# A change to a kernel

A Trainium2 kernel in raw Bass. Each change is traced through the code before it is run; then its result is given, and at the end why.

## The inputs

From the reference program:

~~~python
D_MODEL = 1024
BATCH = 1
SEQ = 512
DEPTH = 1
DEC_BATCH = 8
DEC_SEQ = 8
PAST_LEN = 2048
PAGE_SIZE = 128
HEAD_DIM = 64
A_WINDOWS = (128, 512, 2048)
A_DILATIONS = (1, 4, 16)
A_GROUPS = 3
A_HEADS_PER_GROUP = 4
A_HEADS = A_GROUPS * A_HEADS_PER_GROUP
A_OUT = A_HEADS_PER_GROUP * HEAD_DIM
B_HEADS = 8
B_OUT = B_HEADS * HEAD_DIM
Q_BLOCK = 128
ROPE_THETA = 10000.0
RMS_EPS = 1e-6
FORGET_BIAS = 2.0
N_EXPERT_GROUPS = 4
EXPERTS_PER_GROUP = 8
INNER_TOP_K = 2
EXPERT_HIDDEN = 256
IN_SPLITS = (A_HEADS * HEAD_DIM, A_HEADS * HEAD_DIM, A_HEADS * HEAD_DIM, B_OUT, B_OUT, B_OUT, B_HEADS, D_MODEL, D_MODEL)
IN_WIDTH = sum(IN_SPLITS)
kernel_name = 'hybrid_dilated_fox_hmoe_step'
~~~

The reference program's inputs, by name, type and shape:

~~~text
x_prompt: float32 [1, 512, 1024]
x_sample: float32 [8, 8, 1024]
cache_a1_kv: float32 [1, 8, 128, 2, 4, 64]
cache_a2_kv: float32 [1, 8, 512, 2, 4, 64]
cache_a3_kv: float32 [1, 8, 2048, 2, 4, 64]
cache_b_k: float32 [1, 160, 128, 8, 64]
cache_b_v: float32 [1, 160, 128, 8, 64]
cache_b_logf: float32 [1, 160, 128, 8]
page_table: int32 [8, 16]
c_prompt: float32 [1, 1024]
c_sample: float32 [8, 1024]
w_ada: float32 [1, 1024, 6144]
b_ada: float32 [1, 6144]
g_pre_mix: float32 [1, 1024]
g_post_mix: float32 [1, 1024]
g_pre_ffn: float32 [1, 1024]
g_post_ffn: float32 [1, 1024]
w_in: float32 [1, 1024, 5896]
b_f: float32 [1, 8]
w_pa: float32 [1, 256, 1024]
w_pb: float32 [1, 512, 1024]
w_o: float32 [1, 1024, 1024]
w_router_group: float32 [1, 1024, 4]
b_router_group: float32 [1, 4]
w_router_expert: float32 [1, 4, 1024, 8]
b_router_expert: float32 [1, 4, 8]
w_exp_gate: float32 [1, 4, 8, 1024, 256]
w_exp_up: float32 [1, 4, 8, 1024, 256]
w_exp_down: float32 [1, 4, 8, 256, 1024]
~~~

## The kernel

This version passes the check below. Parts that the changes do not touch are left out, as marked.

~~~python
import numpy as np
import concourse.bass as bass
from concourse import mybir
from concourse.alu_op_type import AluOpType as ALU
from contextlib import ExitStack
F32 = mybir.dt.float32
I32 = mybir.dt.int32
U32 = mybir.dt.uint32
ACT = mybir.ActivationFunctionType
AX = mybir.AxisListType.X
ds = bass.ds
P = 128
D = 1024
KD = D // P
# ... lines 15 to 17 left out
TILES = SEQ // P + 1
# ... lines 19 to 22 left out
HD = 64
# ... lines 24 to 29 left out
CH = 8
CW = QKV // CH
ADA = 6 * D // 512
# ... lines 33 to 35 left out
NEG = -1e30
WIN = (128, 512, 2048)
DIL = (1, 4, 16)
# ... lines 39 to 45 stand in the diff
RING = 4
class Link:
    def __init__(self, eng, sem):
        self.eng, self.sem, self.n, self.loop = eng, sem, 0, 0
    def __call__(self, ins):
        self.n += 1
        ins.then_inc(self.sem, 1)
        self.eng.wait_ge(self.sem, self.loop + self.n)
class Memory:
    def weights(self, b):
        u = (b + 2) % RING
        return self.w[:, u * EXPERT_W:(u + 1) * EXPERT_W]
def build(nc, I, O):
    with ExitStack() as ctx:
        m = Memory()
        m.sb = lambda name, shape, dt=F32: ctx.enter_context(nc.sbuf_tensor(name, shape, dt))
        m.ident = m.sb("ident", [P, P])
# ... lines 63 to 68 left out
        m.obT = m.sb("obT", [P, 4, NT])
        m.banks = [ctx.enter_context(nc.psum_tensor(f"bank{b}", [P, 512], F32)) for b in range(8)]
# ... lines 71 to 91 left out
        m.w_in = [ctx.enter_context(nc.semaphore(f"w_expert_in{u}")) for u in range(RING)]
        m.x1 = m.sb("x1", [P, TILES, D])
        m.wt = m.sb("weights", [P, TILES, TOPK])
        m.posy = m.sb("y_rows", [P, TILES, TOPK], I32)
        m.ownf = m.sb("owner_f", [1, OVER + 1])
        m.owni = m.sb("owner", [1, OVER + 1], I32)
# ... lines 98 to 100 left out
def constants():
# ... lines 102 to 106 left out
    half = HD // 2
# ... lines 108 to 138 left out
    before = ((pg // PAGES == col // PAGES) & (pg < col)).astype(np.float32)
# ... lines 140 to 154 left out
def spread_steps(m, terms, ready, freed):
    steps = [(slot, c0 + half, half, g, new) for slot, c0, g in terms for half in range(2) for new in range(2)]
    def tensor(nc, pe):
        for n, (slot, c, half, g, new) in enumerate(steps):
# ... lines 159 to 164 left out
    def vector(nc, dve):
        for n, (slot, c, half, g, new) in enumerate(steps):
# ... lines 167 to 172 left out
            else:
                nc.vector.scalar_tensor_tensor(out, src, 1.0 if slot == 0 else 0.0,
                                               g[0:rows, half * 512:half * 512 + 512],
                                               ALU.add, ALU.mult).then_inc(freed, 1)
# ... lines 177 to 181 left out
def phase_a(nc, I, O, m):
    with ExitStack() as ctx:
        sb = lambda name, shape, dt=F32: ctx.enter_context(nc.sbuf_tensor(name, shape, dt))
        used = []
        def sem(name):
            used.append(ctx.enter_context(nc.semaphore("a_" + name)))
            return used[-1]
        RING = 2
# ... lines 190 to 198 left out
        x = m.qkv[:, :, 0:D]
        sq = m.qkv[:, :, D:2 * D]
        t1 = brow[:, :, :].rearrange("p a n -> p (a n)")[:, 0:AW].rearrange("p (h e) -> p h e", e=HD // 2)
        t2 = brow[:, :, :].rearrange("p a n -> p (a n)")[:, AW:2 * AW].rearrange("p (h e) -> p h e", e=HD // 2)
        con, cond, rows_in, gain_in, bias_in, rope_in = [sem(n) for n in ("const", "cond", "rows", "gain", "bias", "rope")]
        chunk_in = [sem(f"chunk{b}") for b in range(RING)]
# ... lines 205 to 210 stand in the diff
        lg_in, lg_exp, lg_ln = sem("lg_in"), sem("lg_exp"), sem("lg_ln")
        block = ctx.enter_context(nc.Block(no_gpsimd_drain=True))
        last = TILES - 1
        assert CH == NSEQ
        m.finished = used
        ROPE_AFTER = 4
        assert ROPE_AFTER * CW >= 2 * AW
        spread_pe, spread_dve, SPREAD = spread_steps(m, [(0, 2, gain), (1, 0, None)], spread, spread_out)
        @block.sync
        def _(sp):
            sp.dma_start(ct[:], I["cond"]).then_inc(cond, 16)
            for n in range(ADA_A + CH):
                if n >= RING:
                    if n - RING < ADA_A:
                        sp.wait_ge(ada, n - RING + 1)
                    else:
                        sp.wait_ge(proj, TILES * (n - RING - ADA_A + 1))
                if n < ADA_A:
                    sp.dma_start(ring[:, n % RING, :], I["w_ada"][n]).then_inc(chunk_in[n % RING], 16)
                else:
                    sp.dma_start(ring[:, n % RING, 0:KD * CW], I["w_qkv"][n - ADA_A]).then_inc(chunk_in[n % RING], 16)
                    s = n - ADA_A
# ... lines 233 to 238 stand in the diff
                        sp.dma_start(m.mod[32 * j:32 * j + 32, 1:ADA // 4, :], I["b_ada"][j, 1:ADA // 4].partition_broadcast(32)).then_inc(bias_in, 16)
                    for i in range(TILES):
                        src = I["x_prompt"][i * P:(i + 1) * P, :] if i < last else I["x_sample"]
                        sp.dma_start(x[0:ROWS[i], i, :], src).then_inc(rows_in, 16)
                    sp.dma_start(m.sel[:], I["sel"]).then_inc(con, 16)
                    sp.dma_start(m.ident[:], I["ident"]).then_inc(con, 16)
# ... lines 245 to 250 stand in the diff
            for u in range(ADA_A):
                pe.wait_ge(chunk_in[u % RING], 16 * (u // RING + 1))
                for k in range(KD):
                    mm = nc.tensor.matmul(m.banks[u][32 * u:32 * u + 32, :], st[:, k, :], ring[:, u % RING, 512 * k:512 * k + 512],
                                          start=k == 0, stop=k == KD - 1)
# ... lines 256 to 259 left out
            for i in range(TILES):
                pe.wait_ge(row_h, i + 1)
                for b in range(2):
# ... lines 263 to 268 left out
                    mm.then_inc(turned, 1)
            pe.wait_ge(hT_d, TILES)
            pe.wait_ge(hT_a, TILES)
            with pe.Fori(0, CH // 2) as c2:
                for u in range(2):
                    pe.wait_ge(chunk_in[u], c2 * 16 + 16 * (ADA_A // RING + 1))
# ... lines 275 to 285 left out
        def _(act):
# ... lines 287 to 298 left out
            nc.scalar.activation(ssq[:, 2, :], ssq[:, 1, :], ACT.Exp, scale=-0.5).then_inc(rstd, 1)
            for i in range(TILES):
                act.wait_ge(turned, 2 * i + 2)
                nc.scalar.activation(m.hT[:, 4:8, i * P:i * P + ROWS[i]],
                                     m.banks[2 * (i % 2) + 1][:, :].rearrange("p (k r) -> p k r", r=P)[:, :, 0:ROWS[i]],
                                     ACT.Copy).then_inc(hT_a, 1)
            with act.Fori(0, CH) as c:
                for i in range(1, TILES, 2):
                    act.wait_ge(proj, c * TILES + i + 1)
                    nc.scalar.activation(m.qkv[:, i, ds(c * CW, CW)], m.banks[i][:, 0:CW], ACT.Copy).then_inc(out_a, 1)
            act.wait_ge(lg_in, 1)
            own(nc.scalar.activation(lt[:, 2, :], lt[:, 1, :], ACT.Exp, scale=-1.0))
# ... lines 311 to 316 stand in the diff
                nc.gpsimd.tensor_tensor(xi, xi, scale_of(m, i, 1)[0:ROWS[i]], ALU.add).then_inc(row_h, 1)
            pool.wait_ge(rope_in, 32)
            for n in range(2 * TILES):
# ... lines 320 to 328 left out
                nc.gpsimd.tensor_tensor(t2[0:ROWS[i]], z, sin, ALU.mult).then_inc(sin_part, 1)
# ... lines 330 to 335 left out
        def _(dve):
# ... lines 337 to 342 left out
            nc.vector.tensor_tensor(st[:], st[:], ct[:], ALU.mult).then_inc(silu, 1)
# ... lines 344 to 355 left out
            for i in range(TILES):
                xi = x[0:ROWS[i], i, :]
                nc.vector.scalar_tensor_tensor(xi, xi, ssq[0:ROWS[i], 2, i:i + 1], scale_of(m, i, 0)[0:ROWS[i]],
                                               ALU.mult, ALU.mult).then_inc(normed, 1)
            for i in range(TILES):
                dve.wait_ge(turned, 2 * i + 1)
# ... lines 362 to 369 left out
            def rotate(n):
# ... lines 371 to 377 left out
                nc.vector.tensor_tensor(t1[0:ROWS[i]], z, cos, ALU.mult).then_inc(cos_part, 1)
# ... lines 379 to 390 left out
            dve.wait_ge(out_d, 3 * (CH + 1))
            dve.wait_ge(out_a, 2 * (CH + 1))
# ... lines 393 to 402 left out
            nc.vector.scalar_tensor_tensor(m.logf[:, :, :].rearrange("p i h -> p (i h)"), lt[:, 0, :], 0.0, lt[:, 3, :],
                                           ALU.min, ALU.subtract).then_inc(dve_own, 1)
            dve.wait_ge(dve_own, own.n + 1)
            dve.wait_ge(dve_half, 2 * TILES)
def phase_b(nc, I, O, m):
    with ExitStack() as ctx:
        sb = lambda name, shape, dt=F32: ctx.enter_context(nc.sbuf_tensor(name, shape, dt))
        def sem(name):
            m.finished.append(ctx.enter_context(nc.semaphore("b_" + name)))
            return m.finished[-1]
# ... lines 413 to 416 left out
        WIDE = 3
        masks = m.obT[:, :, :].rearrange("p a n -> p (a n)")[:, 0:256 + 512 + 512]
        sbuf = sb("scores", [P, WIDE * 1280])
# ... lines 420 to 474 left out
        last = {rnd: max(u for u, t in enumerate(UNITS) if t["rnd"] == rnd) for rnd in range(6)}
# ... lines 476 to 491 left out
        piece_buf = [m.oaT[:, :, :].rearrange("p a n -> p (a n)")[:, 0:2 * 512],
                     m.obT[:, :, :].rearrange("p a n -> p (a n)")[:, 256 + 512 + 512:256 + 512 + 512 + 2 * 512]]
        chunks_before = {rnd: sum(k for r, k in AT_ROUND.items() if r < rnd) // 4 for rnd in range(6)}
        ordered, ORDER = ORDER, []
        for what, n in ordered:
            ORDER.append((what, n))
            if what == "scores" and UNITS[n]["rnd"] in AT_ROUND:
                rnd = UNITS[n]["rnd"]
# ... lines 500 to 506 stand in the diff
        qk_t, qk_ao, qk_do = sem("qk_turned"), sem("qk_act_out"), sem("qk_dve_out")
        scores, seg_out, mx, ex = sem("scores"), sem("seg_out"), sem("max"), sem("exp")
# ... lines 509 to 511 left out
        fin_t, fin_d, fin_a, dve_own = sem("out_turned"), sem("outT_dve"), sem("outT_act"), sem("dve_own")
        block = ctx.enter_context(nc.Block(no_gpsimd_drain=True))
        @block.sync
# ... lines 515 to 523 stand in the diff
                    sp.wait_ge(ada, n - 1)
                sp.dma_start(piece_buf[n % 2], I["w_ada"][c][:, part * 2 * 512:(part + 1) * 2 * 512]).then_inc(piece_in[n % 2], 16)
            piece(0)
            piece(1)
            n = 0
            for g in range(GROUPS):
                keep = min(WIN[g], SEQ) // P
                for part, col in ((0, KA), (1, VA)):
                    src = m.qkv[:, 4 - keep:4, col + g * AH * HD:col + (g + 1) * AH * HD]
                    dst = O[f"a{g + 1}_prompt"][:, part * AH * HD:(part + 1) * AH * HD].rearrange("(i p) n -> p i n", p=P)
                    sp.dma_start(dst, src).then_inc(stored, 16)
                    n += 1
                    for s in range(NSEQ):
                        sp.dma_start(O[f"a{g + 1}_sample"][s, BUFROWS[g] - DEC:BUFROWS[g], part * AH * HD:(part + 1) * AH * HD],
                                     m.qkv[s * DEC:(s + 1) * DEC, 4, col + g * AH * HD:col + (g + 1) * AH * HD]).then_inc(stored, 16)
                        n += 1
            for name, src in (("bk", m.qkv[:, :, KB:KB + BW]), ("bv", m.qkv[:, :, VB:VB + BW]), ("blogf", m.logf[:, :, :])):
                sp.dma_start(O[name + "_prompt"].rearrange("(i p) n -> p i n", p=P), src[:, 0:4, :]).then_inc(stored, 16)
                sp.dma_start(O[name + "_sample"], src[0:NS, 4, :]).then_inc(stored, 16)
                n += 2
            for x in range(2, len(PIECES)):
                piece(x)
            sp.wait_ge(stored, 16 * n)
        @block.gpsimd
# ... lines 548 to 554 stand in the diff
                t = UNITS[n]
                g, (b, w) = t["grp0"] + x, t["groups"][x]
                if g >= 2:
                    pe.wait_ge(pt_a if g % 2 else pt_d, g // 2)
                for y in range(w):
                    mm = nc.tensor.transpose(m.banks[3 + g % 2][:, y * P:(y + 1) * P],
                                             sbuf[:, t["at"] + (b + y) * P:t["at"] + (b + y + 1) * P], m.ident[:, :])
# ... lines 562 to 633 left out
        def _(act):
            act.wait_ge(zero, 1)
# ... lines 636 to 643 left out
            def result(n):
# ... lines 645 to 647 left out
                nc.scalar.activation(t["out"], m.banks[5 + n % 2][:, 0:HD], ACT.Copy, scale=den[:, 1, n:n + 1]).then_inc(o_out, 1)
            for what, n in ORDER:
                if what == "qk" and n % 2 == 0:
# ... lines 651 to 657 left out
                    nc.scalar.activation(dst, m.banks[7][:, :], ACT.Copy, scale=SCALE).then_inc(qk_ao, 1)
                elif what == "scores":
# ... lines 660 to 662 left out
                    nc.scalar.activation(s, s, ACT.Exp, bias=nmax[:, n:n + 1], accum_out=den[:, 0, n:n + 1]).then_inc(ex, 1)
                elif what == "values":
                    t = UNITS[n]
                    for x, (b, w) in enumerate(t["groups"]):
                        g = t["grp0"] + x
                        if g % 2:
# ... lines 669 to 671 left out
                            nc.scalar.activation(pt[:, g % 3, 0:w * P], m.banks[3 + g % 2][:, 0:w * P], ACT.Copy).then_inc(pt_a, 1)
# ... lines 673 to 675 left out
            for n, (c, dst, col) in enumerate(OUT_T):
                if n % 2:
                    act.wait_ge(fin_t, n + 1)
                    nc.scalar.activation(dst[:, c, 0:SEQ], m.banks[n % 2][:, :], ACT.Copy).then_inc(fin_a, 1)
            act.wait_ge(fin_a, len(OUT_T) // 2)
        @block.vector
        def _(dve):
            own = Link(dve, dve_own)
            dve.wait_ge(zero, 1)
# ... lines 685 to 695 left out
            for h in range(BH):
                dve.wait_ge(cum, h + 1)
                nc.vector.tensor_scalar(cb[:, h, :], m.banks[3 + h % 2][:, :], -1.0, None, ALU.mult).then_inc(cum_out, 1)
# ... lines 699 to 703 left out
            for what, n in ORDER:
# ... lines 705 to 717 left out
                    nc.vector.tensor_tensor(mod, m.banks[7][32 * (c % 4):32 * (c % 4) + 32, :], mod, ALU.add).then_inc(ada_out, 1)
                elif what == "scores":
# ... lines 720 to 727 stand in the diff
                        bias = cb[:, t["h"], 0:w] if t["kind"] == "b" else masks[:, end_mask[x] - w:end_mask[x]]
                        nc.vector.tensor_tensor(s, m.banks[bank][:, 0:w], bias, ALU.add).then_inc(seg_out, 1)
                    dve.wait_ge(seg_out, t["seg0"] + len(t["segs"]))
                    if t["kind"] == "b":
                        s = sbuf[:, t["at"] + t["width"] - P:t["at"] + t["width"]]
                        own(nc.vector.tensor_tensor(s, s, diag, ALU.add))
                    nc.vector.tensor_reduce(nmax[:, n:n + 1], sbuf[:, t["at"]:t["at"] + t["width"]], AX, ALU.max, negate=True).then_inc(mx, 1)
# ... lines 735 to 751 left out
def phase_c(nc, I, O, m):
# ... lines 753 to 756 left out
    R = NB + NA
# ... lines 758 to 761 left out
    with ExitStack() as ctx:
        sb = lambda name, shape, dt=F32: ctx.enter_context(nc.sbuf_tensor(name, shape, dt))
        sem = lambda name: ctx.enter_context(nc.semaphore("c_" + name))
# ... lines 765 to 803 left out
        turned, kt_d, kt_a, scored, new_scored, s_out = [sem(n) for n in ("turned", "t_dve", "t_act", "scored", "new_scored", "score_out")]
        cur, mx, ex, rd, v_used, pv_done, o_out = [sem(n) for n in ("now", "max", "exp", "recip", "v_used", "pv", "o_out")]
        scan, totals, pre, setup, dve_own, filled = [sem(n) for n in ("scan", "totals", "prefix", "setup", "dve_own", "filled")]
# ... lines 807 to 816 left out
        def at_least(eng, s, value):
            if not isinstance(value, int) or value > 0:
                eng.wait_ge(s, value)
        row = lambda t, s, n: t[ds(s * n, n)]
# ... lines 821 to 892 left out
        def _(pe):
# ... lines 894 to 918 left out
            def score_chunk(s, base, k):
                n = base + k
                c, x = k // 3, k % 3
                S = m.banks[c % 2]
# ... lines 923 to 1018 left out
        def _(act):
# ... lines 1020 to 1025 left out
            copy = lambda o, i: nc.scalar.activation(o, i, ACT.Copy)
# ... lines 1027 to 1046 left out
        def _(dve):
            own = Link(dve, dve_own)
            copy = lambda o, i: nc.vector.tensor_copy(o, i)
# ... lines 1050 to 1052 left out
            for h in range(BH):
                nc.vector.tensor_tensor_scan(cum[:, h, :], ones, by_head[:, h, :], 0.0, ALU.mult, ALU.add).then_inc(scan, 1)
# ... lines 1055 to 1059 left out
            nc.vector.tensor_copy(lfx.rearrange("p (h q) -> p h q", q=DEC),
                                  m.lfn[:, :].unsqueeze(2).to_broadcast([NS, BH, DEC])).then_inc(scan, 1)
            dve.wait_ge(totals, 2)
            own(nc.vector.tensor_copy(off, m.banks[6][:, 0:BH]))
            for h in range(BH):
                nc.vector.tensor_scalar(cum[:, h, :], cum[:, h, :], off[:, h:h + 1], -1.0, ALU.add, ALU.mult).then_inc(pre, 1)
            nc.vector.scalar_tensor_tensor(new_bias[:], m.banks[7][0:NB, 0:NS], -1.0, new_mask[0:NB, :], ALU.mult, ALU.add).then_inc(pre, 1)
            dve.wait_ge(pre, BH + 1)
            def scores(s, base):
# ... lines 1069 to 1074 left out
                nc.vector.tensor_tensor(sc[0:NB, PAST:PAST + DEC], m.banks[0][0:NB, 0:DEC],
                                        new_bias[:, ds(s * DEC, DEC)], ALU.add).then_inc(s_out, 1)
# ... lines 1077 to 1079 left out
                nc.vector.tensor_reduce(nm[:, 0:1], sc[:], AX, ALU.max, negate=True).then_inc(mx, 1)
            def add_bias(s, c):
# ... lines 1082 to 1085 left out
                S = m.banks[c % 2]
                cols = slice(512 * c, 512 * (c + 1))
                if c < 3:
                    nc.vector.tensor_tensor(sc[:, cols], S[0:R, :], bias[:, cols], ALU.add).then_inc(s_out, 1)
                else:
                    nc.vector.tensor_tensor(sc[0:NB, cols], S[0:NB, :], bias[0:NB, cols], ALU.add).then_inc(s_out, 1)
                    nc.vector.tensor_tensor(sc[NB:R, 512 * c:A_COLS], S[NB:R, 0:P], bias[NB:R, 512 * c:A_COLS], ALU.add).then_inc(s_out, 1)
            def values(v, base):
# ... lines 1094 to 1101 left out
                for rows, w in ((slice(0, NB), BW), (slice(NB, R), AH * HD)):
                    nc.vector.scalar_tensor_tensor(osb[rows, 0:w], m.banks[6][rows, 0:w], dn[rows, 1:2], own_mask[rows, 0:w],
                                                   ALU.mult, ALU.mult).then_inc(o_out, 1)
# ... lines 1105 to 1108 left out
def phase_d(nc, I, O, m):
    with ExitStack() as ctx:
        sb = lambda name, shape, dt=F32: ctx.enter_context(nc.sbuf_tensor(name, shape, dt))
        sem = lambda name: ctx.enter_context(nc.semaphore("d_" + name))
# ... lines 1113 to 1123 left out
        junk = sb("squares", [P, D])
# ... lines 1125 to 1138 left out
        t32 = m.mod[:, 0, 2 * P:2 * P + TILES * EXPERTS].rearrange("p (i e) -> p i e", e=EXPERTS)
        oh = junk[:, 0:3 * TILES * EXPERTS].rearrange("p (c i e) -> p c i e", c=3, i=TILES)
# ... lines 1141 to 1147 stand in the diff
        chunk_in = [sem(f"gates{n}") for n in range(4)]
        rank_in = sem("rank_consts")
        gain_in, pa_in, wo_in, x_in, con_in, zeroed, table_z, h2_out = [sem(n) for n in (
            "gains", "w_p", "w_o", "rows", "const", "zeros", "table_zero", "h2_out")]
        spread, spread_out, m_pe, m_act, m_y, m_dve = [sem(n) for n in ("spread", "spread_out", "merge", "sigmoid", "weighted", "mixed")]
        t_pe, t_d, t_a, wo_pe, wo_out, sq, rq, rs = [sem(n) for n in ("turned", "t_dve", "t_act", "w_o_out", "w_o_read", "squares", "mean", "rstd")]
        x_ok, hn, h_ok, lg_pe, lg_out = [sem(n) for n in ("residual", "scaled", "h2", "logits", "logits_out")]
        dve_own, act_own, ex_in, ex_out, oh_ok, rank_pe, pos_ok, placed = [sem(n) for n in (
# ... lines 1156 to 1171 left out
        def _(sp):
# ... lines 1173 to 1187 left out
            sp.dma_start(later[:], I["over_ids"]).then_inc(con_in, 16)
            sp.dma_start(rankc, I["rank_consts"]).then_inc(rank_in, 16)
            sp.wait_ge(zeroed, 1)
            sp.dma_start(m.table, zero[:]).then_inc(table_z, 16)
# ... lines 1192 to 1196 left out
            def expert_in(u):
                sp.dma_start(m.weights(u), I["w_exp"][u]).then_inc(m.w_in[u], 16)
# ... lines 1199 to 1211 left out
        def _(pe):
# ... lines 1213 to 1215 left out
            for what, half, i in ORDER:
                r = slice(i * P, i * P + ROWS[i])
                if what == "merge":
                    u = units
                    units += 1
                    for b in range(2):
                        if u:
                            pe.wait_ge(m_act, 2 * u - 1 + b)
                        pe.wait_ge(chunk_in[2 * half + b], 16)
# ... lines 1225 to 1276 left out
            for i in range(TILES + 1):
                out = m.banks[0][:, i * EXPERTS:(i + 1) * EXPERTS] if i < TILES else m.banks[1][:, 0:EXPERTS]
                upto = min(i + 1, TILES)
# ... lines 1280 to 1341 left out
        def _(dve):
# ... lines 1343 to 1350 left out
            for what, half, i in ORDER:
# ... lines 1352 to 1380 left out
                nc.vector.tensor_scalar(ss[rows, i, 3:4], ss[rows, i, 0:1], 1.0 / D, EPS, ALU.mult, ALU.add).then_inc(rq, 1)
                dve.wait_ge(rs, 2 * i + 1)
                for h in range(2):
                    c = slice(h * 512, h * 512 + 512)
                    nc.vector.scalar_tensor_tensor(mix[rows, i, c], m.banks[6 + h][rows, :], ss[rows, i, 6:7],
                                                   scale_of(m, i, 2)[rows, c], ALU.mult, ALU.mult).then_inc(wo_out, 1)
# ... lines 1387 to 1390 left out
                nc.vector.tensor_scalar(ss[rows, i, 3:4], ss[rows, i, 2:3], 1.0 / D, EPS, ALU.mult, ALU.add).then_inc(rq, 1)
                dve.wait_ge(rs, 2 * i + 2)
                nc.vector.scalar_tensor_tensor(mix[rows, i, :], m.x1[rows, i, :], ss[rows, i, 7:8], scale_of(m, i, 0)[rows],
                                               ALU.mult, ALU.mult).then_inc(hn, 1)
# ... lines 1395 to 1443 left out
            n_e, more, upto, base = (cnt[:, k, :] for k in range(4))
# ... lines 1445 to 1450 left out
            for c in range(TOPK):
# ... lines 1452 to 1463 left out
                own(V.tensor_tensor(blk, blk, z, ALU.mult))
                own(V.tensor_tensor(blk, blk, e, ALU.add))
                own(V.scalar_tensor_tensor(rank, q, -float(SLOTS), rank, ALU.mult, ALU.add))
                own(V.scalar_tensor_tensor(f[:, 12, :], rank, float(BLOCKS), blk, ALU.mult, ALU.add))
                own(V.scalar_tensor_tensor(f[:, 13, :], blk, float(SLOTS), rank, ALU.mult, ALU.add))
# ... lines 1469 to 1477 stand in the diff
def phase_e(nc, I, O, m):
    with ExitStack() as ctx:
        sb = lambda name, shape, dt=F32: ctx.enter_context(nc.sbuf_tensor(name, shape, dt))
        sem = lambda name: ctx.enter_context(nc.semaphore("e_" + name))
        DOWN = 2 * HID * KD
        tab = sb("slot_rows", [SLOTS, BLOCKS], I32)
        idx = sb("row_now", [SLOTS, 2, 1], I32)
# ... lines 1485 to 1496 stand in the diff
        xw = sem("more_w")
        block = ctx.enter_context(nc.Block(no_gpsimd_drain=True))
        def at_least(eng, s, value):
            if not isinstance(value, int) or value > 0:
                eng.wait_ge(s, value)
        class Turn:
            def __init__(self, i, off):
                self.n, self.p, self.u = i * RING + off, off % 2, off % RING
                self.two_back = i * RING + off - 1
                self.half, self.round = i * (RING // 2) + off // 2, i + off // RING
        class Single:
            def __init__(self, j):
                self.n = self.half = self.round = self.two_back = j
                self.p = self.u = 0
        def gather(pool, s, t, col):
            b, p = t.n, t.p
            at_least(pool, s["turned"], t.two_back)
            nc.gpsimd.tensor_copy(idx[:, p, :], tab[:, ds(col, 1)]).then_inc(s["idx"], 1)
            pool.wait_ge(s["idx"], 2 * b + 1)
            nc.gpsimd.tensor_tensor(pad[:, 0, :], tab[:, 0:1], tab[:, 0:1], ALU.add).then_inc(s["idx"], 1)
            pool.indirect_dma_start(out=hg[:, p, :], out_offset=None, in_=m.h2,
                                    in_offset=bass.IndirectOffsetOnAxis(ap=idx[:, p, :], axis=0)).then_inc(s[f"gathered{p}"], 16)
        def turn(pe, s, t):
            b, p = t.n, t.p
# ... lines 1521 to 1526 stand in the diff
            mm.then_inc(s["turned"], 1)
        def gate_up(pe, s, t, arrived):
            b, p, u = t.n, t.p, t.u
            pe.wait_ge(s["tT_dve"], b + 1)
            pe.wait_ge(s["tT_act"], b + 1)
# ... lines 1532 to 1555 stand in the diff
            eng.wait_ge(s["turned"], b + 1)
            at_least(eng, s["gu"], b)
            copy(hgT[:, 4 * x:4 * x + 4, :], m.banks[x][:, 0:4 * SLOTS].rearrange("p (k r) -> p k r", r=SLOTS)).then_inc(s[name], 1)
        def act_exp(s, act, t):
# ... lines 1560 to 1566 stand in the diff
            dve.wait_ge(s["exp"], b + 1)
# ... lines 1568 to 1590 stand in the diff
            for u in range(RING):
                at(0, u)
            with eng.Fori(1, EXPERTS // RING) as i:
                for u in range(RING):
# ... lines 1595 to 1597 left out
        def further(eng, body, after=None):
            n = eng.value_load(m.owni[0:1, OVER:OVER + 1], min_val=0, max_val=OVER)
            with eng.If(n > 0):
                with eng.Fori(0, n) as j:
# ... lines 1602 to 1607 stand in the diff
            with sp.Fori(0, EXPERTS // RING - 1) as i:
                for u in range(RING):
                    t = Turn(i, u)
# ... lines 1611 to 1626 stand in the diff
            for u in range(RING):
                gather(pool, S, Turn(0, u), u)
            with pool.Fori(1, EXPERTS // RING) as i:
                for u in range(RING):
                    gather(pool, S, Turn(i, u), i * RING + u)
# ... lines 1632 to 1642 stand in the diff
                if before:
                    gate_up(pe, S, before, win[before.u])
                if third:
                    turn_act(pe, S, third)
                if t:
                    turn(pe, S, t)
                if third:
                    down(pe, S, third)
# ... lines 1651 to 1657 stand in the diff
                down(pe, X, t)
            further(pe, body)
        @block.scalar
        def _(act):
            copy = lambda o, i: nc.scalar.activation(o, i, ACT.Copy)
            def step(t, before, third):
                if before:
                    act_exp(S, act, before)
# ... lines 1666 to 1678 stand in the diff
            copy = lambda o, i: nc.vector.tensor_copy(o, i)
            own, more_own = Link(dve, S["dve_own"]), Link(dve, X["dve_own"])
            def step(t, before, third):
                if third:
                    actT_out(S, dve, third)
                if t:
# ... lines 1685 to 1699 stand in the diff
        sb = lambda name, shape, dt=F32: ctx.enter_context(nc.sbuf_tensor(name, shape, dt))
        sem = lambda name: ctx.enter_context(nc.semaphore("f_" + name))
        got = m.w[:, 0:TOPK * TILES * D].rearrange("p (c i n) -> p c i n", c=TOPK, i=TILES)
        gain = sb("gain_ffn", [P, D])
        junk = sb("f_squares", [P, D])
        ss = sb("f_sums", [P, 4, TILES])
        gain_in, spread, spread_out, picked, summed, sq, rq, rs, done, stored, dve_own, act_own = [sem(n) for n in (
            "gain", "spread", "spread_out", "picked", "summed", "squares", "mean", "rstd", "rows_done", "stored", "dve_own", "act_own")]
# ... lines 1708 to 1711 left out
        def _(sp):
            sp.dma_start(gain[:], I["g_post_ffn"].partition_broadcast(P)).then_inc(gain_in, 16)
            for i in range(TILES):
                sp.wait_ge(done, i + 1)
                dst = O["y_prompt"][i * P:(i + 1) * P, :] if i < TILES - 1 else O["y_sample"]
                sp.dma_start(dst, m.x1[0:ROWS[i], i, :]).then_inc(stored, 16)
            sp.wait_ge(stored, 16 * TILES)
            sp.wait_ge(m.s_keep, 16 * GROUPS * NSEQ)
        @block.gpsimd
        def _(pool):
            for i in range(TILES):
                for c in range(TOPK):
                    pool.indirect_dma_start(out=got[0:ROWS[i], c, i, :], out_offset=None, in_=m.y,
                                            in_offset=bass.IndirectOffsetOnAxis(ap=m.posy[0:ROWS[i], i, c:c + 1], axis=0)).then_inc(each[i], 16)
# ... lines 1726 to 1729 left out
        def _(act):
            own = Link(act, act_own)
            for i in range(TILES):
# ... lines 1733 to 1738 left out
                nc.scalar.activation(ss[r, 3, i:i + 1], ss[r, 2, i:i + 1], ACT.Exp, scale=-0.5).then_inc(rs, 1)
        @block.vector
        def _(dve):
# ... lines 1742 to 1751 left out
            for i in range(TILES + 1):
                if i < TILES:
# ... lines 1754 to 1756 left out
                    nc.vector.scalar_tensor_tensor(got[r, 0, i, :], got[r, 1, i, :], m.wt[r, i, 1:2], got[r, 0, i, :],
                                                   ALU.mult, ALU.add).then_inc(summed, 1)
                if i >= 1:
                    finish(i - 1)
                if i < TILES:
                    dve.wait_ge(sq, i + 1)
                    nc.vector.tensor_scalar(ss[r, 1, i:i + 1], ss[r, 0, i:i + 1], 1.0 / D, EPS, ALU.mult, ALU.add).then_inc(rq, 1)
def kernel(**inputs):
# ... lines 1765 to 1768 left out
    def tiles(w, parts):
        k, n = w.shape
        w = w.reshape(k // P, P, parts, n // parts)
        return c(w.transpose(2, 1, 0, 3)).reshape(parts, P, -1)
    cond = np.zeros((32, D), np.float32)
    cond[0], cond[1:1 + NSEQ] = a["c_prompt"][0], a["c_sample"]
# ... lines 1775 to 1782 stand in the diff
        "cond": cond.reshape(32, KD, P).transpose(2, 1, 0),
        "w_ada": tiles(a["w_ada"][0], ADA),
        "b_ada": a["b_ada"][0].reshape(ADA // 4, 4, 512).transpose(1, 0, 2),
        "w_qkv": tiles(w_in[:, :QKV], CH), "w_gates": tiles(gates, 4), "b_f": a["b_f"][0],
# ... lines 1787 to 1807 left out
    arrays, I, O = {}, {}, {}
    for name, arr in ins.items():
        arrays["in_" + name] = arr = c(arr)
        I[name] = nc.dram_tensor("in_" + name, arr.shape, mybir.dt.from_np(arr.dtype), kind="ExternalInput").ap()
# ... lines 1812 to 1826 left out
~~~

## The check

Each version is built for the chip and then run in the instruction-level simulator with its race detector on. The run must end, and the outputs must be finite and agree with the reference within bounds. A version can fail by a data race, a semaphore race, a deadlock, NaN or inf, wrong values, a read of memory that it has not written, or a refusal by the build. The simulator fills memory that was never written with NaN and refuses most reads of bytes that still belong to an earlier tile.

## Change 1, to the kernel above

~~~diff
--- before.py
+++ after.py
@@ -39,7 +39,7 @@
 BUFROWS = [min(w, PAST) for w in WIN]
 NG, NE, TOPK, HID = 4, 8, 2, 256
 EXPERTS = NG * NE
-SLOTS = 96
+SLOTS = 64
 OVER = NT * TOPK // SLOTS
 BLOCKS = EXPERTS + OVER
 EXPERT_W = (2 * HID * D + HID * D) // P
@@ -205,6 +205,8 @@
         silu, ada, mod_out, spread, spread_out = [sem(n) for n in ("silu", "ada", "mod_out", "spread", "spread_out")]
         sum_sq, rstd, normed, row_h, turned, hT_d, hT_a = [sem(n) for n in (
             "sum_sq", "rstd", "normed", "row_h", "turned", "hT_dve", "hT_act")]
+        zeros, y_fill = sem("zeros"), sem("y_fill")
+        zero_rows = m.obT[0:SLOTS, :, :].rearrange("p a n -> p (a n)")[:, 0:D]
         proj, out_d, out_a = sem("proj"), sem("proj_dve"), sem("proj_act")
         dve_own, act_own, sin_part, cos_part, pool_half, dve_half = [sem(n) for n in (
             "dve_own", "act_own", "sin_part", "cos_part", "pool_half", "dve_half")]
@@ -233,6 +235,9 @@
                     for g in range(GROUPS):
                         keep = BUFROWS[g] - DEC
                         sp.dma_start(O[f"a{g + 1}_sample"][s, 0:keep, :], I[f"cache_a{g + 1}"][s, DEC:DEC + keep, :]).then_inc(m.s_keep, 16)
+                    sp.wait_ge(zeros, 1)
+                    for j in range(s * OVER // CH, (s + 1) * OVER // CH):
+                        sp.dma_start(m.y[(EXPERTS + j) * SLOTS:(EXPERTS + j + 1) * SLOTS, :], zero_rows).then_inc(y_fill, 16)
                 if n == 1:
                     for j in range(4):
                         sp.dma_start(brow[32 * j:32 * j + 32, 0, :], I["b_ada"][j, 0].partition_broadcast(32)).then_inc(bias_in, 16)
@@ -245,6 +250,7 @@
                     sp.dma_start(gain[:], I["g_pre_mix"].partition_broadcast(P)).then_inc(gain_in, 16)
                     sp.dma_start(bf[:], I["b_f"].partition_broadcast(P)).then_inc(rope_in, 16)
                     sp.dma_start(rope[:], I["rope"]).then_inc(rope_in, 16)
+            sp.wait_ge(y_fill, 16 * OVER)
         @block.tensor
         def _(pe):
             pe.wait_ge(silu, 2)
@@ -311,6 +317,7 @@
             nc.scalar.activation(lt[:, 3, :], lt[:, 2, :], ACT.Ln, bias=1.0).then_inc(lg_ln, 1)
         @block.gpsimd
         def _(pool):
+            nc.gpsimd.memset(zero_rows, 0.0).then_inc(zeros, 1)
             for i in range(TILES):
                 pool.wait_ge(normed, i + 1)
                 xi = x[0:ROWS[i], i, :]
@@ -500,7 +507,6 @@
                 k, x, size = AT_ROUND[rnd], n - first[rnd], last[rnd] - first[rnd] + 1
                 ORDER += [("ada", 4 * chunks_before[rnd] + y) for y in range(k * x // size, k * (x + 1) // size)]
         OUT_T = [(c, m.obT, QB) for c in range(4)] + [(c, m.oaT, QA) for c in range(2)]
-        y_fill = sem("y_fill")
         mask_in, con_in, stored = sem("masks"), sem("tri"), sem("stored")
         own_t, own_d, own_a, zero = sem("own_rows_turned"), sem("own_rows_dve"), sem("own_rows_act"), sem("zeroed")
         cum, cum_out = sem("cum"), sem("cum_out")
@@ -515,9 +521,6 @@
         def _(sp):
             sp.dma_start(tri, I["tri"]).then_inc(con_in, 16)
             sp.dma_start(masks[:], I["masks_prompt"]).then_inc(mask_in, 16)
-            sp.wait_ge(zero, 2)
-            for j in range(OVER):
-                sp.dma_start(m.y[(EXPERTS + j) * SLOTS:(EXPERTS + j + 1) * SLOTS, :], sbuf[0:SLOTS, 1536:1536 + D]).then_inc(y_fill, 16)
             def piece(n):
                 c, part = PIECES[n]
                 if n >= 2:
@@ -548,7 +551,6 @@
         def _(pool):
             nc.gpsimd.memset(m.q_b[:], 0.0)
             nc.gpsimd.memset(m.q_a[:], 0.0).then_inc(zero, 1)
-            nc.gpsimd.memset(sbuf[:, 1536:1536 + D], 0.0).then_inc(zero, 1)
         @block.tensor
         def _(pe):
             def turn_probs(n, x):
@@ -720,8 +722,6 @@
                     t = UNITS[n]
                     if t["buf_free"]:
                         dve.wait_ge(pt_t, t["buf_free"])
-                    if n == 3:
-                        dve.wait_ge(y_fill, 16 * OVER)
                     for x, (bank, lhs, rhs, off, w) in enumerate(t["segs"]):
                         dve.wait_ge(scores, t["seg0"] + x + 1)
                         s = sbuf[:, t["at"] + off:t["at"] + off + w]
@@ -1141,7 +1141,8 @@
         f = sb("per_row", [P, 16, TILES])
         cnt = sb("counts", [P, 4, EXPERTS])
         rankc = m.mod[:, 0, 0:2 * P]
-        own32 = junk[0:1, 3 * TILES * EXPERTS:3 * TILES * EXPERTS + OVER * EXPERTS].rearrange("p (j e) -> p j e", e=EXPERTS)
+        OWN = OVER // 2
+        own32 = junk[0:1, 3 * TILES * EXPERTS:3 * TILES * EXPERTS + OWN * EXPERTS].rearrange("p (j e) -> p j e", e=EXPERTS)
         zero = sb("zeros", [SLOTS, BLOCKS], I32)
         post = sb("table_at", [P, TILES, TOPK], I32)
         later = sb("over_ids", [1, OVER])
@@ -1469,9 +1470,11 @@
                 own(V.tensor_copy(post[:, :, c:c + 1].rearrange("p i a -> p (i a)"), f[:, 12, :]))
                 own(V.tensor_copy(m.posy[:, :, c:c + 1].rearrange("p i a -> p (i a)"), f[:, 13, :]))
             dve.sem_inc(pos_ok, 1)
-            own(V.tensor_tensor(own32, upto[0:1, :].unsqueeze(1).to_broadcast([1, OVER, EXPERTS]),
-                                later[:, :].unsqueeze(2).to_broadcast([1, OVER, EXPERTS]), ALU.is_le))
-            own(V.tensor_reduce(m.ownf[:, 0:OVER], own32, AX, ALU.add))
+            assert OVER == 2 * OWN
+            for j in (0, OWN):
+                own(V.tensor_tensor(own32, upto[0:1, :].unsqueeze(1).to_broadcast([1, OWN, EXPERTS]),
+                                    later[:, j:j + OWN].unsqueeze(2).to_broadcast([1, OWN, EXPERTS]), ALU.is_le))
+                own(V.tensor_reduce(m.ownf[:, j:j + OWN], own32, AX, ALU.add))
             own(V.tensor_scalar(m.ownf[:, 0:OVER], m.ownf[:, 0:OVER], float(EXPERTS - 1), None, ALU.min))
             own(V.tensor_scalar(m.ownf[:, OVER:OVER + 1], upto[0:1, EXPERTS - 1:EXPERTS], -float(EXPERTS), None, ALU.add))
             own(V.tensor_copy(m.owni[:], m.ownf[:]))
@@ -1485,12 +1488,13 @@
         pad = sb("unread", [SLOTS, 1, 1], I32)
         hg = sb("rows", [SLOTS, 2, D])
         hgT = sb("rows_t", [P, KD, SLOTS])
-        ac = sb("act", [SLOTS, 2, 2, HID])
+        ac = sb("act", [P, 2, 2, HID // 2])
         acT = sb("act_t", [P, HID // P, SLOTS])
-        y = sb("y_buf", [SLOTS, 2, D])
+        assert 2 * SLOTS == P and HID == 2 * P
+        y = sb("y_buf", [P, 2, D // 2])
         tab_in = sem("table")
         def sems(tag):
-            names = ("idx", "gathered0", "gathered1", "turned", "tT_dve", "tT_act", "gu", "exp", "act", "act_turned", "actT", "down", "y_act", "y_dve", "stored0", "stored1", "dve_own")
+            names = ("idx", "gathered0", "gathered1", "turned", "tT_dve", "tT_act", "gu", "exp", "act", "act_turned", "actT", "down", "y_act", "stored0", "stored1", "dve_own")
             return {n: sem(tag + n) for n in names}
         S, X = sems("main_"), sems("more_")
         win = m.w_in
@@ -1521,6 +1525,7 @@
             pe.wait_ge(s[f"gathered{p}"], t.half * 16 + 16)
             at_least(pe, s["tT_dve"], b)
             at_least(pe, s["tT_act"], b)
+            nc.tensor.transpose(m.banks[7][:, 0:P], m.ident[:, :], m.ident[:, :])
             for k in range(KD):
                 mm = nc.tensor.transpose(m.banks[k // 4][:, (k % 4) * SLOTS:(k % 4 + 1) * SLOTS], hg[:, p, k * P:(k + 1) * P],
                                          m.ident[0:SLOTS, 0:SLOTS])
@@ -1532,24 +1537,24 @@
             pe.wait_ge(arrived, t.round * 16 + 16)
             at_least(pe, s["act"], t.two_back)
             for k in range(KD):
-                mm = nc.tensor.matmul(m.banks[2 + p][0:SLOTS, :], hgT[:, k, :], m.weights(u)[:, k * 512:(k + 1) * 512], start=k == 0, stop=k == KD - 1)
+                for x in range(2):
+                    mm = nc.tensor.matmul(m.banks[2 + p][x * SLOTS:(x + 1) * SLOTS, 0:HID], hgT[:, k, :],
+                                          m.weights(u)[:, (2 * k + x) * HID:(2 * k + x + 1) * HID], start=k == 0, stop=k == KD - 1)
             mm.then_inc(s["gu"], 1)
         def turn_act(pe, s, t):
             b, p = t.n, t.p
             pe.wait_ge(s["act"], b + 1)
             at_least(pe, s["actT"], b)
+            nc.tensor.transpose(m.banks[4][:, 0:P], ac[:, p, 1, :], m.ident[:, :]).then_inc(s["act_turned"], 1)
+        def down(pe, s, t):
+            b, p, u = t.n, t.p, t.u
+            pe.wait_ge(s["actT"], b + 1)
+            at_least(pe, s["y_act"], t.two_back)
             for k in range(HID // P):
-                mm = nc.tensor.transpose(m.banks[4][:, k * SLOTS:(k + 1) * SLOTS], ac[:, p, 1, k * P:(k + 1) * P], m.ident[0:SLOTS, 0:SLOTS])
-            mm.then_inc(s["act_turned"], 1)
-        def down(pe, s, t):
-            b, u = t.n, t.u
-            pe.wait_ge(s["actT"], b + 1)
-            at_least(pe, s["y_act"], b)
-            at_least(pe, s["y_dve"], b)
-            for h in range(2):
-                for k in range(HID // P):
-                    c = DOWN + k * D + h * 512
-                    mm = nc.tensor.matmul(m.banks[5 + h][0:SLOTS, :], acT[:, k, :], m.weights(u)[:, c:c + 512], start=k == 0, stop=k == HID // P - 1)
+                for x in range(2):
+                    c = DOWN + k * D + x * 512
+                    mm = nc.tensor.matmul(m.banks[5 + p][x * SLOTS:(x + 1) * SLOTS, :], acT[:, k, :], m.weights(u)[:, c:c + 512],
+                                          start=k == 0, stop=k == HID // P - 1)
             mm.then_inc(s["down"], 1)
         def rows_out(eng, copy, s, t, x, name):
             b = t.n
@@ -1560,7 +1565,7 @@
             b, p = t.n, t.p
             act.wait_ge(s["gu"], b + 1)
             at_least(act, s["act_turned"], t.two_back)
-            nc.scalar.activation(ac[:, p, 0, :], m.banks[2 + p][0:SLOTS, 0:HID], ACT.Exp, scale=-1.0).then_inc(s["exp"], 1)
+            nc.scalar.activation(ac[:, p, 0, :], m.banks[2 + p][:, 0:P], ACT.Exp, scale=-1.0).then_inc(s["exp"], 1)
         def act_mul(s, dve, t, own):
             b, p = t.n, t.p
             own.n, own.loop = 0, b * 3
@@ -1568,23 +1573,23 @@
             a, o = ac[:, p, 0, :], ac[:, p, 1, :]
             own(nc.vector.tensor_scalar(a, a, 1.0, None, ALU.add))
             own(nc.vector.reciprocal(a, a))
-            own(nc.vector.tensor_tensor(a, m.banks[2 + p][0:SLOTS, 0:HID], a, ALU.mult))
-            nc.vector.tensor_tensor(o, m.banks[2 + p][0:SLOTS, HID:2 * HID], a, ALU.mult).then_inc(s["act"], 1)
+            own(nc.vector.tensor_tensor(a, m.banks[2 + p][:, 0:P], a, ALU.mult))
+            nc.vector.tensor_tensor(o, m.banks[2 + p][:, P:2 * P], a, ALU.mult).then_inc(s["act"], 1)
         def actT_out(s, dve, t):
             b = t.n
             dve.wait_ge(s["act_turned"], b + 1)
             at_least(dve, s["down"], b)
             nc.vector.tensor_copy(acT[:, :, :].rearrange("p k r -> p (k r)"), m.banks[4][:, 0:HID // P * SLOTS]).then_inc(s["actT"], 1)
-        def y_out(eng, copy, s, t, h, name):
+        def y_out(s, act, t):
             b, p = t.n, t.p
-            eng.wait_ge(s["down"], b + 1)
-            at_least(eng, s[f"stored{p}"], t.half * 16)
-            copy(y[:, p, h * 512:(h + 1) * 512], m.banks[5 + h][0:SLOTS, :]).then_inc(s[name], 1)
+            act.wait_ge(s["down"], b + 1)
+            at_least(act, s[f"stored{p}"], t.half * 32)
+            nc.scalar.activation(y[:, p, :], m.banks[5 + p][:, :], ACT.Copy).then_inc(s["y_act"], 1)
         def store(sp, s, t, row):
             b, p = t.n, t.p
             sp.wait_ge(s["y_act"], b + 1)
-            sp.wait_ge(s["y_dve"], b + 1)
-            sp.dma_start(m.y[ds(row * SLOTS, SLOTS), :], y[:, p, :]).then_inc(s[f"stored{p}"], 16)
+            for x in range(2):
+                sp.dma_start(m.y[ds(row * SLOTS, SLOTS), x * 512:(x + 1) * 512], y[x * SLOTS:(x + 1) * SLOTS, p, :]).then_inc(s[f"stored{p}"], 16)
         def pipeline(eng, step):
             def at(i, off):
                 step(*(Turn(i, off - d) if not isinstance(i, int) or 0 <= off - d < EXPERTS else None for d in range(3)))
@@ -1602,6 +1607,9 @@
                     body(j)
                 if after:
                     after(n)
+        def further_in(sp, j):
+            e = sp.value_load(m.owni[0:1, ds(j, 1)], min_val=0, max_val=EXPERTS - 1)
+            sp.dma_start(m.weights(0), I["w_exp"][ds(e, 1)].rearrange("a p n -> (a p) n")).then_inc(xw, 16)
         @block.sync
         def _(sp):
             sp.dma_start(tab[:], m.table).then_inc(tab_in, 16)
@@ -1611,16 +1619,20 @@
                     sp.wait_ge(S["down"], t.n + 1)
                     sp.dma_start(m.weights(u), I["w_exp"][ds(t.n + RING, 1)].rearrange("a p n -> (a p) n")).then_inc(win[u], 16)
                     store(sp, S, t, t.n)
+            n = sp.value_load(m.owni[0:1, OVER:OVER + 1], min_val=0, max_val=OVER)
+            sp.wait_ge(S["down"], EXPERTS - RING + 1)
+            with sp.If(n > 0):
+                further_in(sp, 0)
             for b in range(EXPERTS - RING, EXPERTS):
                 store(sp, S, Turn(0, b), b)
-            sp.wait_ge(S["stored0"], 16 * EXPERTS // 2)
-            sp.wait_ge(S["stored1"], 16 * EXPERTS // 2)
-            def body(j):
-                e = sp.value_load(m.owni[0:1, ds(j, 1)], min_val=0, max_val=EXPERTS - 1)
-                sp.wait_ge(X["stored0"], j * 16)
-                sp.dma_start(m.weights(0), I["w_exp"][ds(e, 1)].rearrange("a p n -> (a p) n")).then_inc(xw, 16)
-                store(sp, X, Single(j), j + EXPERTS)
-            further(sp, body)
+            sp.wait_ge(S["stored0"], 32 * EXPERTS // 2)
+            sp.wait_ge(S["stored1"], 32 * EXPERTS // 2)
+            with sp.If(n > 0):
+                store(sp, X, Single(0), EXPERTS)
+                with sp.Fori(1, n) as j:
+                    sp.wait_ge(X["down"], j)
+                    further_in(sp, j)
+                    store(sp, X, Single(j), j + EXPERTS)
         @block.gpsimd
         def _(pool):
             pool.wait_ge(tab_in, 16)
@@ -1632,11 +1644,11 @@
             pool.wait_ge(S["turned"], EXPERTS)
             pool.wait_ge(S["idx"], 2 * EXPERTS)
             def body(j):
-                at_least(pool, X["stored0"], j * 16)
+                at_least(pool, X["stored0"], j * 32)
                 gather(pool, X, Single(j), j + EXPERTS)
                 pool.wait_ge(X["idx"], j * 2 + 2)
                 pool.wait_ge(X["gathered0"], j * 16 + 16)
-            further(pool, body, lambda n: pool.wait_ge(X["stored0"], n * 16))
+            further(pool, body, lambda n: pool.wait_ge(X["stored0"], n * 32))
         @block.tensor
         def _(pe):
             def step(t, before, third):
@@ -1651,7 +1663,7 @@
             pipeline(pe, step)
             def body(j):
                 t = Single(j)
-                at_least(pe, X["stored0"], j * 16)
+                at_least(pe, X["stored0"], j * 32)
                 turn(pe, X, t)
                 gate_up(pe, X, t, xw)
                 turn_act(pe, X, t)
@@ -1666,13 +1678,13 @@
                 if t:
                     rows_out(act, copy, S, t, 1, "tT_act")
                 if third:
-                    y_out(act, copy, S, third, 1, "y_act")
+                    y_out(S, act, third)
             pipeline(act, step)
             def body(j):
                 t = Single(j)
                 rows_out(act, copy, X, t, 1, "tT_act")
                 act_exp(X, act, t)
-                y_out(act, copy, X, t, 1, "y_act")
+                y_out(X, act, t)
             further(act, body)
         @block.vector
         def _(dve):
@@ -1685,15 +1697,12 @@
                     rows_out(dve, copy, S, t, 0, "tT_dve")
                 if before:
                     act_mul(S, dve, before, own)
-                if third:
-                    y_out(dve, copy, S, third, 0, "y_dve")
             pipeline(dve, step)
             def body(j):
                 t = Single(j)
                 rows_out(dve, copy, X, t, 0, "tT_dve")
                 act_mul(X, dve, t, more_own)
                 actT_out(X, dve, t)
-                y_out(dve, copy, X, t, 0, "y_dve")
             further(dve, body)
 def phase_f(nc, I, O, m):
     with ExitStack() as ctx:
@@ -1775,8 +1784,8 @@
     w_in = a["w_in"][0]
     gates = w_in[:, QKV:]
     weg, weu, wed = (a[n][0].reshape(EXPERTS, *a[n].shape[-2:]) for n in ("w_exp_gate", "w_exp_up", "w_exp_down"))
-    gu = np.concatenate([weg.reshape(EXPERTS, KD, P, HID), weu.reshape(EXPERTS, KD, P, HID)], axis=3)
-    gu = gu.transpose(0, 2, 1, 3).reshape(EXPERTS, P, -1)
+    gu = np.stack([weg.reshape(EXPERTS, KD, P, 2, HID // 2), weu.reshape(EXPERTS, KD, P, 2, HID // 2)], axis=4)
+    gu = gu.transpose(0, 2, 1, 3, 4, 5).reshape(EXPERTS, P, -1)
     down = wed.reshape(EXPERTS, HID // P, P, D).transpose(0, 2, 1, 3).reshape(EXPERTS, P, -1)
     ins = {
         "x_prompt": a["x_prompt"][0], "x_sample": a["x_sample"].reshape(NS, D),
~~~

### Trace

**1. Hunks in order.**
- `SLOTS` goes from 96 to 64. `OVER` becomes 576*2//64 = 18 and `BLOCKS` 50.
- Phase A gains semaphores `zeros` and `y_fill`, the view `zero_rows` (`m.obT`, 64 x 1024), 18 fill DMAs into `m.y`, a final wait and a Pool memset.
- Phase B loses its `y_fill` semaphore, the fill, the scores memset and two waits.
- Phase D computes owners in two halves, `OWN` = 9.
- Phase E reshapes `ac` to [128,2,2,128] and `y` to [128,2,512]. It drops `y_dve` and adds a dummy transpose to bank 7.
- In phase E, gate/up and down write two 64-partition halves, down uses banks 5+p, and each store is two DMAs (32 per block).
- `further_in` moves the first overflow weight load ahead of the last stores.
- The host `gu` layout changes.

**2. Phase A fill.** SP waits `zeros` >= 1, and Pool's memset is its first instruction and waits for nothing. For s=0, j runs over 0..1; s=3 gives 6..8; s=7 gives 15..17, 18 in total. `sp.wait_ge(y_fill, 16 * OVER)` needs 288, and 18*16 = 288. Phase B's mask load into `obT` follows that wait on the same queue. Any other user of `obT` in lines 190 to 198 is left out.

**3. Phase B removals.** `zero` now reaches 1, and the printed waits on ACT and DVE ask for 1. The n == 3 wait protected the source at columns 1536:2560, which the fill no longer uses. Score segments are written by `tensor_tensor` before the reduce. Any wait in lines 562 to 633 is left out.

**4. Owners.** Would 18*32 columns fit in `junk`? 480 + 576 = 1056 exceeds 1024, and the two halves avoid this: 480 + 288 = 768. The second half overwrites `own32` after `own(V.tensor_reduce(...))` has waited. Slices 0:9 and 9:18 cover `ownf`. The ceiling of 18 overflow blocks holds, since 1152/64 = 18.

**5. Gate and up.** `gu` becomes (expert, p, k, half x, gate/up, 128). Columns (2k+x)*256 hold gate half x, then up half x. The output is `banks[2 + p][x*64:(x+1)*64, 0:256]`, with M = 64. Does the x=1 start at k=0 clear the x=0 sum? The Trainium skill's PSUM page says first_mm clears bits per bank and written quadrant: x=0 covers quadrants 0-1 and x=1 covers 2-3, so the groups are independent. Start partition 64 is a valid column position.

**6. Activation and down.** `ac` partition x*64+r, column c, is hidden unit x*128+c. The 128x128 transpose gives bank 4 [c, x*64+r]. `actT_out` copies 2*64 = 128 columns, so `acT[:, k, :]` is half k, matching the down weights at 4096 + k*1024 + x*512. Each DVE operation has one PSUM input. The `own` count is 3 per block, matching `b * 3`.

**7. Bank 5+p.** Down of b waits `y_act` >= b-1, so block b-2 has left the bank. Block 0 waits for nothing, block 16 waits 15, and block 31 waits 30. The dummy transpose writes bank 7, which no printed phase E instruction reads; `ident` is loaded in phase A.

**8. Main stores.** Both DMAs of block b add 16 each. `y_out` waits `t.half * 32`: block 2 waits 32, block 16 waits 256, block 30 waits 15*32 = 480. The next store in that slot is issued only after the new `y_act`, so each wait asks for the full sum. The end waits are 512 = 16*32. Columns x*512 and partitions x*64 agree with the bank halves.

**9. Early weight load.** Is `weights(0)` free? Its last main user is block 28, and SP waits `S["down"]` >= 29. Later, `X["down"]` >= j guards each reload. PE's `xw` wait of j*16+16 meets exactly one load per trip.

**10. Zero-trip loop.** For n=1, `Fori(1, n)` has no trips. The Trainium skill does not say how the builder handles that, so no fault is claimed.

**11. Switch from main to overflow: buffer `y`.** Old order on SP: wait S stored0 and stored1, then load the weights and increment `xw`. PE's overflow gate_up waited on `xw`, so everything after it followed the end of every main store. New order on SP: `further_in(sp, 0)`, then stores 28 to 31, then the stored waits. `xw` therefore no longer implies any of those stores.

Trace the first overflow block with n > 0. ACT runs `y_out(X, act, Single(0))`, which has p = 0 and writes `y[:, 0, :]`. It waits X down >= 1 and X stored0 >= 0, which is met at once. Main block 30 also has p = 0, and its two store DMAs read `y[:, 0, :]`.

Could another path order them?
- ACT's last main wait on slot 0 is 480, covering blocks up to 28 only. Block 31's wait concerns slot 1.
- Pool waits `S["turned"]` and `S["idx"]`, then X stored0 >= 0, then gathers.
- PE waits X stored0 >= 0, the X gather, X tT and `xw`.
- DVE waits only X turned, exp and act_turned.
- SP's waits for 512 come after the `xw` DMA was issued, and its next action is a store that itself waits for X y_act.

No path leads from completion of block 30's store to ACT's write. The DMA's read and ScalarE's write of the same bytes are unordered.

**12. PSUM at the same switch.** X down 0 writes bank 5, which ACT read for block 30. X exp comes later on ACT, and the skill calls ScalarE's queue strict FIFO. X down depends on X exp through DVE, so the bank is free.

**13. Condition.** The overflow path needs an expert with more than 64 of the 1152 assignments, against a mean of 36. With 64 slots rather than 96 this is more likely, though the inputs do not settle it. With n = 0 the access never happens.

**14. Weighing.** Layouts, bank reuse and counts hold. The lost order between main block 30's stores and the first overflow `y_out` is met whenever an overflow block exists, whatever the timing. The forecast is a data race on `y[:, 0, :]`; a pass remains possible if no expert overflows.

Verdict before the run: it fails with a data race (chance of passing: 32 in 100).

### Result

The version failed with a data race.

~~~text
RaceCondition: Single-core race (core 0)
WRITE(y_buf) without proper synchronization with prior op READ(y_buf) that updates e_main_stored0 to 496, but this WRITE only waited on e_main_stored0 >= 480 since its last clear or decrement (10 increments before that are not counted). The prior op is SDMA packets on HWDGE queue of SP (qSPDynamicHW) engines 0,1,2,3,4,5,6,7,8,9,10,11,12,13,14,15 (#672 on engine 0).
Prior Instruction I-7147 :  SP DMACopy wait:S[e_main_y_act]>=31 out=[dt.float32@y_set+1966080:[[1024, 64], [1, 512]]] in=[dt.float32@y_buf_set:[[1024, 64], [1, 512]]] queue=qSPDynamicHW mode=Copy oob_is_err=True cce_op=AluOpType.bypass single_packet=False ant_dge_precooked=False  update:S[e_main_stored0]+=16
Current Instruction I-7922 : ACT Activation wait:S[e_more_stored0]>=R[Activation_tmp_7919] out=[dt.float32@y_buf_set:[[1024, 128], [1, 512]]] in=[dt.float32@bank5_set:[[512, 128], [1, 512]], 0, 1, 0] func=ActivationFunctionType.Copy  update:S[e_more_y_act]++1
~~~

## Trying a fix

Step 11 found this: the prior DMACopy is a block 30 store adding 16 to `e_main_stored0`, and the current Activation is the overflow `y_out` on `y_buf`. Only 480 is covered. ACT must wait for all 512 once, before its overflow body, keeping the early load.

~~~diff
--- before.py
+++ after.py
@@ -1686,4 +1686,5 @@
                 act_exp(X, act, t)
                 y_out(X, act, t)
+            act.wait_ge(S["stored0"], 32 * EXPERTS // 2)
             further(act, body)
         @block.vector
~~~

Sixteen even blocks add 32 each, so 512 covers both block 30 stores before ACT enters the overflow path. SP issues those stores after main `y_act` alone, so no cycle of waits arises. Slot 1 is not written there, and later overflow trips already wait on `X["stored0"]`. The wait also orders ACT's reading of bank 5. What remains is a fault not yet reached, such as `Fori(1, n)` with no trips. Chance of passing: 85 in 100.

The patched version deadlocked.

~~~text
DeadlockException: Deadlock detected!
simulate(): machine quiescent with 5 timeline(s) still parked — deadlock:
  The program has branches, so an instruction said to be still to come may never run.
  Core 0: SP is stuck at I-8564 (FusedRegOps, just before kernel.py:1592): e_more_y_act (Sem115) is 1 and must be >= 2. Everything found on this core that adds to it has run; ACT I-7923 (Activation, kernel.py:1587) is the last in program order.
  Core 0: DVE is stuck at I-8154 (EventSemaphore, just before kernel.py:174): barrier_Pool_Activation_PE_DVE_SP_release (Sem97) is 0 and must be >= 1. PL I-8158 (EventSemaphore, just before kernel.py:1734) would add 4, but comes 1 instruction after I-8157, where PL is stuck; 1 more instruction would add to it.
[cut]
~~~

### A second try, on top of the first

The first race is gone: ACT's overflow `y_out` ran, and a second fault that the race hid now shows. SP waits for `e_more_y_act` >= 2 where it is 1 and every increment has run, so there was one overflow block, n = 1. SP's `store(sp, X, Single(0), EXPERTS)` needs 1. On SP the value 2 is asked only by `Single(1)`, inside `with sp.Fori(1, n) as j:`. `X["down"]` had reached 1, so that body ran once though its range is empty. Step 10 left this open. Change 1's peeled loop set it off; `further` guards its `Fori(0, n)` by `n > 0`. DVE's barrier wait lists Pool, SP and the others together and is likely a consequence; the message is cut. The loop needs its own guard, `n > 1`.

~~~diff
--- before.py
+++ after.py
@@ -1630,4 +1630,5 @@
             with sp.If(n > 0):
                 store(sp, X, Single(0), EXPERTS)
+            with sp.If(n > 1):
                 with sp.Fori(1, n) as j:
                     sp.wait_ge(X["down"], j)
~~~

With n = 1 SP now stores block 0 and skips the loop, so no second `y_act` is awaited; Pool's final wait for 32 is met by that block's two DMAs. With n > 1 the trips are unchanged. The other loops with printed bounds have at least one trip. The risk is what the deadlock still hid: phase F and the comparison of the outputs after the new layouts, which the trace found consistent. Chance of passing: 88 in 100.

The patched version passed the check.

The run confirms both hunks together on these inputs, not on a chip; the first hunk alone deadlocked, and the second alone was not run. By the reported count there was one overflow block, so the loop's trips stay unproven. Both faults are cured, but the wait also holds back overflow `rows_out` and `act_exp`, which never write `y`; just before `y_out` would do. "after main `y_act` alone" is false: SP also waits for `S["down"]`, which main blocks alone raise here, so there is still no cycle.

## Why change 1 failed

The Trainium skill's DMA page gives the rule: only the full completion increment shows that a DMA is finished. Before the change, `xw` carried that order to ACT; a chip has no order here either, so a late store could send overflow rows to block 30's place.

The second rule is the run's: a `Fori` whose range may be empty needs an `If` that excludes it, as `If(n > 0)` did around `Fori(0, n)`.

The trace in hindsight. The forecast of a data race was right, and step 11 decided it. It missed a second fault: step 10 raised the loop with no trips and claimed none, and the first repair then deadlocked there. The patched version passes with both mended.

Three side claims are false. Step 4: the slices 0:9 and 9:18 cover `ownf[:, 0:OVER]`, not all of `ownf`, whose column 18 a later line writes. Step 6: "Each DVE operation has one PSUM input"; in `act_mul` the add of 1.0 and the `reciprocal` have none, so the true statement is at most one. Step 11: "DVE waits only X turned, exp and act_turned"; it also waits on X `gu` and X `down` (both >= 0 on the first trip) and on its own semaphore. None of these follows block 30's store, so the finding stands.

Step 13's doubt is settled too: these inputs do overflow an expert. Steps 2 and 3 left uses in unprinted lines open.

To carry over. When a load is moved ahead of a wait for store completion, list every engine that was ordered after those stores only through that load's semaphore, and check each one's first write to the stored buffer, above all where a second semaphore set starts again from 0. When a first trip is peeled off a loop and the range of the rest may be empty, guard the rest against having no trips.
